# A change to a kernel

A Trainium2 kernel in Tile for eight cores. Each change is traced through the code before it is run; then its result is given, and at the end why.

## The inputs

From the reference program:

~~~python
D_MODEL = 1024
BATCH = 1
SEQ = 2048
DEPTH = 1
GRID_W = 64
HEAD_DIM = 64
ATTN_WIDTH = D_MODEL // 2
N_HEADS = ATTN_WIDTH // HEAD_DIM
N_KV_HEADS = max(1, N_HEADS // 4)
KV_WIDTH = N_KV_HEADS * HEAD_DIM
CONV_CH = D_MODEL - ATTN_WIDTH
CONV_GROUPS = 8
CONV_GROUP_DIM = CONV_CH // CONV_GROUPS
MIX_WIDTH = ATTN_WIDTH + CONV_CH
IN_COLS = ATTN_WIDTH + 2 * KV_WIDTH + 2 * CONV_CH
CONV_WIDTH = 31
FFN_CONV_WIDTH = 3
D_FF = (11 * D_MODEL // 4 + 127) // 128 * 128
ROPE_THETA = 10000.0
ROPE_FREQS = HEAD_DIM // 4
Q_BLOCK = 128
EPS = 1e-6
ALPHA = (2.0 * DEPTH) ** 0.25
BETA = (8.0 * DEPTH) ** -0.25
kernel_name = "hybrid_attn_conformer_convffn_deepnorm_adaln"
_first_inputs = setup_float32
_narrow_inputs = setup_float32
~~~

The reference program's inputs, by name, type and shape, before any split over the cores:

~~~text
x: bfloat16 [1, 2048, 1024]
c: bfloat16 [1, 1024]
w_ada: bfloat16 [1, 1024, 6144]
b_ada: bfloat16 [1, 6144]
w_in: bfloat16 [1, 1024, 1792]
q_norm_g: bfloat16 [1, 64]
k_norm_g: bfloat16 [1, 64]
conv_dw_w: bfloat16 [1, 31, 512]
conv_dw_b: bfloat16 [1, 512]
conv_ln_g: bfloat16 [1, 512]
conv_ln_b: bfloat16 [1, 512]
w_conv_pw2: bfloat16 [1, 512, 512]
attn_out_g: bfloat16 [1, 8, 64]
conv_out_g: bfloat16 [1, 8, 64]
w_o: bfloat16 [1, 1024, 1024]
ln1_g: bfloat16 [1, 1024]
ln1_b: bfloat16 [1, 1024]
w_up: bfloat16 [1, 1024, 5632]
ffn_dw_w: bfloat16 [1, 3, 5632]
ffn_dw_b: bfloat16 [1, 5632]
w_down: bfloat16 [1, 2816, 1024]
ln2_g: bfloat16 [1, 1024]
ln2_b: bfloat16 [1, 1024]
~~~

## The kernel

This version passes the check below. Lines that stand in the diff are not repeated here, as marked.

~~~python
# ... lines 1 to 3 stand in the diff
from concourse import libnrt, mybir
f32 = mybir.dt.float32
f32r = mybir.dt.float32r
bf = mybir.dt.bfloat16
AF = mybir.ActivationFunctionType
ALU = mybir.AluOpType
AX = mybir.AxisListType
PSUM = bass.MemoryType.PSUM
G8 = [list(range(8))]
EPS = 1e-6
ALPHA = 2.0 ** 0.25
def input_shard_spec():
    eight = ("core_a", "core_b", "hbm")
    return {"c": (None, eight), "w_ada": (None, eight, None)}
def _tables():
    s = 2048
    inv = (10000.0 ** (-np.arange(16, dtype=np.float32) / np.float32(16))).astype(np.float32)
    t = np.arange(s)
    ar = (t // 64).astype(np.float32)[:, None] * inv
    ac = (t % 64).astype(np.float32)[:, None] * inv
    ang = np.concatenate([ar, ar, ac, ac], 1)
    ang = np.concatenate([ang, ang], 1).T
    cs = np.stack([np.cos(ang), np.sin(ang)], 1).astype(np.float32)
    rt = np.zeros((128, 128), np.float32)
    for b in range(0, 128, 32):
        for d in range(16):
            rt[b + 16 + d, b + d] = -1.0
            rt[b + d, b + 16 + d] = 1.0
    bo = np.zeros((128, 128), np.float32)
    bo[:64, :64] = 1 / 64
    bo[64:, 64:] = 1 / 64
# ... lines 35 to 42 stand in the diff
    out = outs[0]
    PE, DVE, ACT, POOL, SP = nc.tensor, nc.vector, nc.scalar, nc.gpsimd, nc.sync
    pid = nc.partition_id()
    cs_np, const_np, mk_np = _tables()
    cs_d = nc.inline_tensor(cs_np)
    const_d = nc.inline_tensor(const_np)
# ... lines 49 to 65 stand in the diff
    e0 = E0.enter_context(tc.tile_pool(name="e0", bufs=1, side="right"))
    AT = ExitStack()
    at = AT.enter_context(tc.tile_pool(name="at", bufs=1))
    A_ = lambda shape, dt, name: at.tile(shape, dt, name=name)
# ... lines 70 to 144 stand in the diff
    DVE.tensor_scalar(se[:], se[:], 1.0, None, op0=ALU.add)
    sr = T([128, 1], f32, "sr")
    DVE.reciprocal(sr[:], se[:])
    sc = T([128, 1], f32, "sc")
    DVE.tensor_tensor(sc[:], cc_t[:], sr[:], op=ALU.mult)
    shl = T([128, 2], bf, "shl")
    DVE.tensor_copy(shl[:, 0:1], sc[:])
# ... lines 152 to 166 stand in the diff
        with tc.collective(replica_groups=G8, shared_outs=[allp[:]], sems=1) as cc:
# ... lines 168 to 277 stand in the diff
    with tc.collective(replica_groups=G8, shared_outs=[VA[:]], sems=1) as cc:
        cc.remote_dma_broadcast_einops(VA[:].rearrange("p r a b c -> p r (a b c)"),
                                       vown[:].rearrange("p a b c -> p (a b c)"),
                                       remote_sem=cc.sems[0], repeat="R p f -> S p R f")
# ... lines 282 to 369 stand in the diff
            cn = e3.tile([128, 256], bf, name="cn", tag="cn", bufs=2)
            DVE.tensor_tensor(cn[:], cen[:, g, :], rsb[:], op=ALU.mult)
            hn = e3.tile([128, 256], f32, name="hn", tag="hn", bufs=2)
# ... lines 373 to 466 stand in the diff
        cc.wait_inc(cc.sems[0], 16, acquire=[EG[:, 1:9, :]])
    DVE.tensor_copy(u2[:, :, 0], EG[:, bass.ds(pid, 1), 8:16].rearrange("p o f -> p (o f)"))
    DVE.tensor_copy(u2[:, :, 257], EG[:, bass.ds(pid + 2, 1), 0:8].rearrange("p o f -> p (o f)"))
    AT.close()
    E3.close()
    F = ExitStack()
    cpool = F.enter_context(tc.tile_pool(name="cp", bufs=1, side="right"))
    fs = F.enter_context(tc.tile_pool(name="fs", bufs=1))
    pf = F.enter_context(tc.tile_pool(name="ps2", bufs=1, space=PSUM))
# ... lines 476 to 481 stand in the diff
        for vg in range(2):
            SP.dma_start(out=wt[:, :, vg, :], in_=wup[:, :, vg * 2816 + ch * 256:vg * 2816 + ch * 256 + 256])
        for s in range(2):
            c = ch * 2 + s
            res = []
            for vg in (1, 0):
                pu = pf.tile([128, 512], f32, name="pu", tag="pu", bufs=4)
                for k in range(8):
                    PE.matmul(pu[:, 0:258], lhsT=wt[:, k, vg, s * 128:s * 128 + 128], rhs=u2[:, k, :], start=k == 0, stop=k == 7)
                ct = vg * 22 + c
                w = lambda i: fv[:, (i + 1) // 2, ((i + 1) % 2) * 44 + ct:((i + 1) % 2) * 44 + ct + 1]
                t = fs.tile([128, 256], f32, name="tc", tag="tc", bufs=4)
                ACT.activation(t[:], pu[:, 0:256], AF.Identity, bias=w(-1), scale=w(0))
                t2 = fs.tile([128, 256], f32, name="tc2", tag="tc2", bufs=4)
                DVE.scalar_tensor_tensor(t2[:], pu[:, 1:257], w(1), t[:], op0=ALU.mult, op1=ALU.add)
                t3 = fs.tile([128, 256], bf, name="tc3", tag="tc3", bufs=4)
                DVE.scalar_tensor_tensor(t3[:], pu[:, 2:258], w(2), t2[:], op0=ALU.mult, op1=ALU.add)
                res.append(t3)
# ... lines 500 to 526 stand in the diff
                r = arm.logical % 8
                base = arm.logical - r
                dst = libnrt.PhysicalAddress.from_phys(libnrt.logical_to_physical_core_id(base, arm.node_id_4),
                                                       node_id=arm.node_id_4)
                mask = libnrt.get_dma_mask_from_physical(arm.pa.phys, dst.phys)
                cc.remote_dma(C[:, r, :], zo[:], remote_sem=s, pid=dst.pnc, routing_id=dst.rid, dma_engine_mask=mask)
                if r == 0:
                    cc.wait_inc(s, 96, acquire=[C[:]])
        SP.dma_start(out=out[0].rearrange("(r t p) n -> t p r n", t=2, p=128)[qt], in_=C[:])
    CCS.close()
    F.close()
    E2.close()
    es.close()
~~~

## The check

Each version is built for the chip and then run in the instruction-level simulator with its race detector on. The run must end, and the outputs must be finite and agree with the reference within bounds. A version can fail by a data race, a semaphore race, a deadlock, NaN or inf, wrong values, a read of memory that it has not written, or a refusal by the build. The simulator fills memory that was never written with NaN and refuses most reads of bytes that still belong to an earlier tile. Tile gives a tile its slot at its first write; tiles of one tag take their slots in the order in which the code first writes them, while other ready work may be reordered; a deadlock over slots is found when the kernel is built.

## Change 1, to the kernel above

~~~diff
--- before.py
+++ after.py
@@ -1,3 +1,4 @@
+from contextlib import ExitStack
 import numpy as np
 import concourse.bass as bass
 import concourse.tile as tile
@@ -35,8 +36,8 @@
     mk = np.ones((8, 128, 2), np.float32)
     mk[0, :, 0] = 0
     mk[7, :, 1] = 0
-    consts = np.stack([np.eye(128, dtype=np.float32), rt, bo,
-                       np.full((128, 128), 1 / 512, np.float32), np.ones((128, 128), np.float32)], 1)
+    id32 = np.tile(np.eye(32, dtype=np.float32), (4, 1))
+    consts = np.concatenate([np.eye(128, dtype=np.float32), rt, bo, id32], 1)
     return np.ascontiguousarray(cs), np.ascontiguousarray(consts), mk
 def kernel(tc, ins, outs):
     nc = tc.nc
@@ -49,17 +50,17 @@
     mk_d = nc.inline_tensor(mk_np)
     x = ins["x"][0]
     w_in = ins["w_in"][0].rearrange("(k p) n -> p k n", p=128)
-    from contextlib import ExitStack
     es = ExitStack()
     pool = lambda name, **kw: es.enter_context(tc.tile_pool(name=name, **kw))
     P = pool("pers", bufs=1)
     WU = pool("wup", bufs=4)
     W = pool("work", bufs=2)
+    DR = es.enter_context(tc.tile_pool(name="dram", bufs=1, space=bass.MemoryType.DRAM))
     PS = ExitStack()
     ps = PS.enter_context(tc.tile_pool(name="ps1", bufs=1, space=PSUM))
     T = lambda shape, dt, name: P.tile(shape, dt, name=name)
-    def pa(name="pa", shape=(128, 512), dt=f32):
-        return ps.tile(list(shape), dt, name=name, tag="st", bufs=2)
+    def pb(name, shape=(128, 512), dt=f32):
+        return ps.tile(list(shape), dt, name=name, tag="b", bufs=3)
     E1 = ExitStack()
     e1 = E1.enter_context(tc.tile_pool(name="e1", bufs=1, side="right"))
     E0 = ExitStack()
@@ -70,75 +71,85 @@
     cc_t = T([128, 1], bf, "c_sb")
     SP.dma_start(out=cc_t[:], in_=ins["c"].rearrange("o p -> p o"))
     xo = T([128, 2, 1024], bf, "xo")
-    SP.dma_start(out=xo[:], in_=x[bass.ds(pid * 256, 256), :].rearrange("(t p) n -> p t n", p=128))
-    wada = e0.tile([128, 6144], bf, name="wada")
-    SP.dma_start(out=wada[:, 0:2048], in_=ins["w_ada"][0][:, 0:2048])
+    for t in range(2):
+        SP.dma_start(out=xo[:, t, :], in_=x[bass.ds(pid * 256 + t * 128, 128), :])
+    wada = e0.tile([128, 2048], bf, name="wada")
+    SP.dma_start(out=wada[:], in_=ins["w_ada"][0][:, 0:2048])
     xh = e0.tile([32, 1024], bf, name="xh")
-    ACT.dma_start(out=xh[0:16, :], in_=x[bass.ds(((pid + 7) % 8) * 256 + 240, 16), :])
-    ACT.dma_start(out=xh[16:32, :], in_=x[bass.ds(((pid + 1) % 8) * 256, 16), :])
-    cf = T([128, 5, 128], f32r, "cf")
-    POOL.dma_start(out=cf[:], in_=const_d[:, :, :])
-    ident, rotT, bones, ones512, ones = (cf[:, i, :] for i in range(5))
-    identb = T([128, 128], bf, "identb")
-    bonesb = T([128, 128], bf, "bonesb")
-    ones512b = T([128, 128], bf, "ones512b")
-    DVE.tensor_copy(identb[:], ident.bitcast(f32))
-    DVE.tensor_copy(ones512b[:], ones512.bitcast(f32))
-    DVE.tensor_copy(bonesb[:], bones.bitcast(f32))
-    wqk = e1.tile([128, 8, 640], f32r, name="wqk")
-    POOL.dma_start(out=wqk[:, :, 512:640], in_=w_in[:, :, 512:640])
-    for kv in range(2):
-        for j in range(4):
-            POOL.dma_start(out=wqk[:, :, j * 128 + kv * 64:j * 128 + kv * 64 + 64],
-                           in_=w_in[:, :, (kv * 4 + j) * 64:(kv * 4 + j) * 64 + 64])
+    SP.dma_start(out=xh[0:16, :], in_=x[bass.ds(((pid + 7) % 8) * 256 + 240, 16), :])
+    SP.dma_start(out=xh[16:32, :], in_=x[bass.ds(((pid + 1) % 8) * 256, 16), :])
+    cf = T([128, 416], f32r, "cf")
+    POOL.dma_start(out=cf[:], in_=const_d[:, :])
+    ident, rotT, bones, id32 = cf[:, 0:128], cf[:, 128:256], cf[:, 256:384], cf[:, 384:416]
+    wkv = e1.tile([128, 8, 256], bf, name="wkv")
+    SP.dma_start(out=wkv[:], in_=w_in[:, :, 512:768])
+    rows1 = e1.tile([128, 128], bf, name="rows1")
+    off = {"b_ada": 0, "q_norm_g": 48, "k_norm_g": 49}
+    SP.dma_start(out=rows1[0:48, :], in_=ins["b_ada"][0].rearrange("(r p) -> r p", p=128))
+    for n in ("q_norm_g", "k_norm_g"):
+        for kv in range(2):
+            SP.dma_start(out=rows1[off[n]:off[n] + 1, kv * 64:kv * 64 + 64], in_=ins[n][0:1, :])
     cs = A_([128, 2, 256], f32, "cs")
-    ACT.dma_start(out=cs[:], in_=cs_d[:, :, bass.ds(pid * 256, 256)])
+    SP.dma_start(out=cs[:], in_=cs_d[:, :, bass.ds(pid * 256, 256)])
     mk = T([128, 2], f32, "mk")
-    ACT.dma_start(out=mk[:], in_=mk_d[bass.ds(pid, 1), :, :].rearrange("o p f -> (o p) f"))
-    rows1 = e0.tile([128, 128], bf, name="rows1")
-    names = [("b_ada", 48), ("conv_dw_b", 4), ("conv_ln_g", 4), ("conv_ln_b", 4)]
-    off = {}
-    o = 0
-    for n, cnt in names:
+    SP.dma_start(out=mk[:], in_=mk_d[bass.ds(pid, 1), :, :].rearrange("o p f -> (o p) f"))
+    wqb = e1.tile([128, 8, 512], bf, name="wqb")
+    SP.dma_start(out=wqb[:], in_=w_in[:, :, 0:512])
+    o = 64
+    for n in ("conv_dw_b", "conv_ln_g", "conv_ln_b"):
         off[n] = o
-        ACT.dma_start(out=rows1[o:o + cnt, :], in_=ins[n][0].rearrange("(r p) -> r p", p=128))
-        o += cnt
+        SP.dma_start(out=rows1[o:o + 4, :].rearrange("r (c i) -> r c i", i=32),
+                     in_=ins[n][0].rearrange("(c r i) -> r c i", c=4, r=4))
+        o += 4
     off["attn_out_g"] = o
     for kv in range(2):
-        ACT.dma_start(out=rows1[o:o + 4, kv * 64:kv * 64 + 64], in_=ins["attn_out_g"][0, kv * 4:kv * 4 + 4, :])
+        SP.dma_start(out=rows1[o:o + 4, kv * 64:kv * 64 + 64], in_=ins["attn_out_g"][0, kv * 4:kv * 4 + 4, :])
     o += 4
     off["conv_out_g"] = o
-    ACT.dma_start(out=rows1[o:o + 4, :], in_=ins["conv_out_g"][0].rearrange("(r k) d -> r (k d)", k=2))
-    o += 4
-    for n in ("q_norm_g", "k_norm_g"):
-        off[n] = o
-        for kv in range(2):
-            ACT.dma_start(out=rows1[o:o + 1, kv * 64:kv * 64 + 64], in_=ins[n][0:1, :])
-        o += 1
-    nrow1 = o
-    rows2 = e0.tile([88, 2, 128], bf, name="rows2")
-    ACT.dma_start(out=rows2[0:44, 0, :], in_=ins["ffn_dw_b"][0].rearrange("(r p) -> r p", p=128))
-    for i, (a, b) in enumerate([(44, 0), (0, 1), (44, 1)]):
-        ACT.dma_start(out=rows2[a:a + 44, b, :], in_=ins["ffn_dw_w"][0, i, :].rearrange("(r p) -> r p", p=128))
-    cdw = e0.tile([31, 512], bf, name="cdw")
-    ACT.dma_start(out=cdw[:], in_=ins["conv_dw_w"][0])
-    SP.dma_start(out=wada[:, 2048:6144], in_=ins["w_ada"][0][:, 2048:6144])
-    wvg = e1.tile([128, 8, 1152], bf, name="wvg")
-    SP.dma_start(out=wvg[:, :, 0:128], in_=w_in[:, :, 640:768])
-    for i in range(2):
-        SP.dma_start(out=wvg[:, :, 128 + i * 512:640 + i * 512], in_=w_in[:, :, 768 + i * 512:1280 + i * 512])
-    gb = T([128, 4, 1024], bf, "gb")
-    for i, n in enumerate(("ln1_g", "ln1_b", "ln2_g", "ln2_b")):
-        SP.dma_start(out=gb[:, i, :], in_=ins[n][0].partition_broadcast(128))
+    SP.dma_start(out=rows1[o:o + 4, :], in_=ins["conv_out_g"][0].rearrange("(r k) d -> r (k d)", k=2))
+    nrow1 = o + 4
+    cdw = e1.tile([31, 512], bf, name="cdw")
+    SP.dma_start(out=cdw[:], in_=ins["conv_dw_w"][0])
+    wglu = e1.tile([128, 8, 1024], bf, name="wglu")
+    SP.dma_start(out=wglu[:, :, 0:512], in_=w_in[:, :, 768:1280])
+    SP.dma_start(out=wglu[:, :, 512:1024], in_=w_in[:, :, 1280:1792])
+    ACT.preload_act_table_set("natural_log_exp_and_others")
     epst = T([128, 1], f32, "epst")
     DVE.memset(epst[:], EPS)
     onet = T([128, 1], f32, "onet")
     DVE.memset(onet[:], 1.0)
     nhalf = T([128, 8], f32, "nhalf")
     POOL.memset(nhalf[:], -0.5)
+    ones512b = T([128, 128], bf, "ones512b")
+    DVE.memset(ones512b[:], 1 / 512)
+    vown = A_([128, 2, 2, 65], bf, "vown")
+    DVE.memset(vown[:, :, :, 64:65], 1.0)
+    mpad = A_([128, 2, 4, 65], f32r, "mpad")
+    DVE.memset(mpad[:].bitcast(f32), 0.0)
+    mB = A_([128, 2, 4], f32r, "mB")
+    KA = A_([128, 8, 256], f32r, "KA")
+    KB = A_([128, 8, 256], f32r, "KB")
+    POOL.memset(KA[64:128, :, :].bitcast(f32), 0.0)
+    POOL.memset(KA[64:65, :, :].bitcast(f32), -1.0)
+    POOL.memset(KB[0:64, :, :].bitcast(f32), 0.0)
+    POOL.memset(KB[0:1, :, :].bitcast(f32), -1.0)
     def rstd_small(dst, var, tmp, n=1, rows=128):
         DVE.tensor_scalar(tmp, var, EPS, None, op0=ALU.add)
         POOL.tensor_tensor(dst, tmp, nhalf[0:rows, 0:n], op=ALU.pow)
+    def stats_finish(st, rows=128):
+        mv = W.tile([128, 2], f32, name="mv")
+        DVE.bn_aggr(mv[0:rows, :], st[0:rows, :, :].rearrange("p a b -> p (a b)"))
+        ve = W.tile([128, 1], f32, name="ve")
+        rs = W.tile([128, 1], f32, name="rs")
+        rstd_small(rs[0:rows, :], mv[0:rows, 1:2], ve[0:rows, :], 1, rows)
+        nb = W.tile([128, 1], f32, name="nb")
+        DVE.scalar_tensor_tensor(nb[0:rows, :], mv[0:rows, 0:1], -1.0, rs[0:rows, :], op0=ALU.mult, op1=ALU.mult)
+        return mv, rs, nb
+    def ln_stats(src, rows=128):
+        st = W.tile([128, 2, 6], f32, name="st6")
+        for h in range(2):
+            DVE.bn_stats(st[0:rows, h, :], src[:, h * 512:h * 512 + 512])
+        return stats_finish(st, rows)
     se = T([128, 1], f32, "se")
     DVE.tensor_scalar(se[:], cc_t[:], -43.0, None, op0=ALU.max)
     ACT.activation(se[:], se[:], AF.Exp, scale=-1.0)
@@ -152,15 +163,12 @@
     DVE.tensor_tensor(shl[:, 1:2], sc[:], shl[:, 0:1], op=ALU.subtract)
     mod = T([128, 48], f32, "mod")
     vec = T([128, nrow1], f32, "vec")
-    pv = pa("pvec", (128, 128), bf)
-    PE.transpose(pv[:, 0:nrow1], rows1[0:nrow1, :], identb[0:nrow1, 0:nrow1])
-    DVE.tensor_copy(vec[:], pv[:, 0:nrow1])
-    for lo, hi in ((0, 16), (16, 48)):
+    identb = T([128, 128], bf, "identb")
+    def mod_stage(lo, hi, wsrc):
         n = hi - lo
-        pm = pa("pmod")
-        for m in range(lo, hi):
-            PE.matmul(pm[:, 2 * (m - lo):2 * (m - lo) + 2], lhsT=wada[:, m * 128:m * 128 + 128], rhs=shl[:],
-                      start=True, stop=True)
+        pm = pb("pmod")
+        for m in range(n):
+            PE.matmul(pm[:, 2 * m:2 * m + 2], lhsT=wsrc[:, m * 128:m * 128 + 128], rhs=shl[:], start=True, stop=True)
         part = T([128, n], f32, f"part{lo}")
         DVE.tensor_reduce(part[:], pm[:, 0:2 * n].rearrange("p (m t) -> p m t", t=2), axis=AX.X, op=ALU.add)
         allp = T([128, 8, n], f32, f"allp{lo}")
@@ -168,110 +176,83 @@
             cc.remote_dma_broadcast_einops(allp[:], part[:], remote_sem=cc.sems[0], repeat="R p f -> S p R f")
             cc.wait_inc(cc.sems[0], 16, acquire=[allp[:]])
         DVE.tensor_reduce(mod[:, lo:hi], allp[:].rearrange("p r m -> p m r"), axis=AX.X, op=ALU.add)
-        DVE.tensor_tensor(mod[:, lo:hi], mod[:, lo:hi], vec[:, off["b_ada"] + lo:off["b_ada"] + hi], op=ALU.add)
+        DVE.tensor_tensor(mod[:, lo:hi], mod[:, lo:hi], vec[:, lo:hi], op=ALU.add)
+    xn = e0.tile([128, 2, 1024], f32r, name="xn")
+    xhn = e0.tile([32, 1024], bf, name="xhn")
+    for t in range(2):
+        mv, rs, nb = ln_stats(xo[:, t, :])
+        ACT.activation(xn[:, t, :], xo[:, t, :], AF.Identity, bias=nb[:], scale=rs[:])
+    DVE.tensor_copy(identb[:], ident.bitcast(f32))
+    mod_stage(0, 16, wada)
+    pv = pb("pvec", (128, 128), bf)
+    PE.transpose(pv[:, 0:50], rows1[0:50, :], identb[0:50, 0:50])
+    DVE.tensor_copy(vec[:, 0:50], pv[:, 0:50])
+    mv, rs, nb = ln_stats(xh[:], 32)
+    DVE.tensor_scalar(xhn[:], xh[:], mv[0:32, 0:1], rs[0:32, :], op0=ALU.subtract, op1=ALU.mult)
     mod1 = T([128, 16], f32, "mod1")
     DVE.tensor_scalar(mod1[:, 0:8], mod[:, 8:16], 1.0, None, op0=ALU.add)
-    DVE.tensor_scalar(mod1[:, 8:16], mod[:, 32:40], 1.0, None, op0=ALU.add)
-    gate = T([128, 2, 1024], bf, "gate")
-    for gi in range(2):
-        for hf in range(2):
-            pg = pa("pgate")
-            for m in range(4):
-                dg = W.tile([128, 128], f32r, name="dg")
-                DVE.tensor_scalar(dg[:], ident.bitcast(f32),
-                                  mod[:, 16 + gi * 24 + hf * 4 + m:17 + gi * 24 + hf * 4 + m], None, op0=ALU.mult)
-                PE.matmul(pg[:, m * 128:m * 128 + 128], lhsT=ones, rhs=dg[:], start=True, stop=True)
-            ACT.copy(gate[:, gi, hf * 512:hf * 512 + 512], pg[:])
-    fv = T([128, 2, 88], f32, "fv")
-    for i in range(2):
-        pf = pa("pf", (128, 128), bf)
-        PE.transpose(pf[:, 0:88], rows2[:, i, :], identb[0:88, 0:88])
-        DVE.tensor_copy(fv[:, i, :], pf[:, 0:88])
-    cw = A_([128, 4, 31], bf, "cw")
-    for g in range(4):
-        pf = pa("pf", (128, 128), bf)
-        PE.transpose(pf[:, 0:31], cdw[:, g * 128:g * 128 + 128], identb[0:31, 0:31])
-        DVE.tensor_copy(cw[:, g, :], pf[:, 0:31])
-    def ln_stats(src, rows=128):
-        st = W.tile([128, 2, 6], f32, name="st6")
-        mv = W.tile([128, 2], f32, name="mv")
-        for h in range(2):
-            DVE.bn_stats(st[0:rows, h, :], src[:, h * 512:h * 512 + 512])
-        DVE.bn_aggr(mv[0:rows, :], st[0:rows, :, :].rearrange("p a b -> p (a b)"))
-        ve = W.tile([128, 1], f32, name="ve")
-        rs = W.tile([128, 1], f32, name="rs")
-        rstd_small(rs[0:rows, :], mv[0:rows, 1:2], ve[0:rows, :], 1, rows)
-        nb = W.tile([128, 1], f32, name="nb")
-        DVE.scalar_tensor_tensor(nb[0:rows, :], mv[0:rows, 0:1], -1.0, rs[0:rows, :], op0=ALU.mult, op1=ALU.mult)
-        return mv, rs, nb
-    xn = e0.tile([128, 3, 1024], f32r, name="xn")
-    POOL.memset(xn[:, 2, :].bitcast(f32), 0.0)
-    for t in range(3):
-        src, rows = (xo[:, t, :], 128) if t < 2 else (xh[:], 32)
-        mv, rs, nb = ln_stats(src, rows)
-        ACT.activation(xn[0:rows, t, :], src, AF.Identity, bias=nb[0:rows, :], scale=rs[0:rows, :])
+    wqk = e1.tile([128, 8, 640], f32r, name="wqk")
+    DVE.tensor_copy(wqk[:, :, 512:640], wkv[:, :, 0:128])
     u32 = e1.tile([128, 8, 256], f32r, name="u32")
     u16 = e1.tile([128, 8, 288], bf, name="u16")
     for d in range(8):
-        pt = pa("ptr")
+        pt = pb("ptr")
         dsl = slice(d * 128, d * 128 + 128)
         for t in range(2):
-            PE.transpose(pt[:, 16 + t * 128:144 + t * 128].bitcast(f32r), xn[:, t, dsl], ident)
-        PE.matmul(pt[:, 0:16], lhsT=xn[:, 2, dsl], rhs=ident[:, 0:16], start=True, stop=True)
-        PE.matmul(pt[:, 272:288], lhsT=xn[:, 2, dsl], rhs=ident[:, 16:32], start=True, stop=True)
-        ACT.activation(u32[:, d, :], pt[:, 16:272], AF.Identity, bias=mod[:, d:d + 1], scale=mod1[:, d:d + 1])
-        DVE.tensor_scalar(u16[:, d, :], pt[:, 0:288], mod1[:, d:d + 1], mod[:, d:d + 1], op0=ALU.mult, op1=ALU.add)
-    DVE.tensor_scalar(u16[:, :, 0:16], u16[:, :, 0:16], mk[:, 0:1], None, op0=ALU.mult)
-    DVE.tensor_scalar(u16[:, :, 272:288], u16[:, :, 272:288], mk[:, 1:2], None, op0=ALU.mult)
+            PE.transpose(pt[:, t * 128:128 + t * 128].bitcast(f32r), xn[:, t, dsl], ident)
+        if d % 3 < 2:
+            ACT.activation(u32[:, d, :], pt[:, 0:256], AF.Identity, bias=mod[:, d:d + 1], scale=mod1[:, d:d + 1])
+        else:
+            DVE.tensor_scalar(u32[:, d, :], pt[:, 0:256], mod1[:, d:d + 1], mod[:, d:d + 1], op0=ALU.mult, op1=ALU.add)
+    ph = pb("phalo", (128, 8, 32), bf)
+    for d in range(8):
+        PE.transpose(ph[:, d, :], xhn[:, d * 128:d * 128 + 128], identb[0:32, 0:32])
     E0.close()
     QW = ExitStack()
     qw = QW.enter_context(tc.tile_pool(name="qw", bufs=2, side="right"))
-    KA = A_([128, 8, 256], f32r, "KA")
-    KB = A_([128, 8, 256], f32r, "KB")
-    POOL.memset(KA[64:128, :, :].bitcast(f32), 0.0)
-    POOL.memset(KA[64:65, :, :].bitcast(f32), -1.0)
-    POOL.memset(KB[0:64, :, :].bitcast(f32), 0.0)
-    POOL.memset(KB[0:1, :, :].bitcast(f32), -1.0)
-    def qk(cols, nt, gname, dst):
+    wadb = qw.tile([128, 4096], bf, name="wadb", tag="wadb", bufs=1)
+    SP.dma_start(out=wadb[:], in_=ins["w_ada"][0][:, 2048:6144])
+    def qk(cols, nt, gname, dst, t1eng):
         n = nt * 256
-        pq = pa("pq")
+        pq = pb("pq")
         for j in range(nt):
             for k in range(8):
                 PE.matmul(pq[:, j * 256:j * 256 + 256], lhsT=wqk[:, k, cols + j * 128:cols + j * 128 + 128],
                           rhs=u32[:, k, :], start=k == 0, stop=k == 7)
-        sq = qw.tile([128, 512], f32r, name="sq")
-        qg = qw.tile([128, 512], f32r, name="qg")
+        sq = qw.tile([128, 512], f32r, name="sq", bufs=1)
+        qg = qw.tile([128, 512], f32r, name="qg", bufs=1)
         ACT.activation(sq[:, 0:n], pq[:, 0:n], AF.Square)
-        ACT.activation(qg[:, 0:n], pq[:, 0:n], AF.Copy, scale=vec[:, off[gname]:off[gname] + 1])
-        pms = pa("pms")
+        og = off[gname]
+        DVE.tensor_scalar(qg[:, 0:n], pq[:, 0:n], vec[:, og:og + 1], None, op0=ALU.mult)
+        pms = pb("pms")
         PE.matmul(pms[:, 0:n], lhsT=bones, rhs=sq[:, 0:n], start=True, stop=True)
-        lg = qw.tile([128, 512], f32, name="lg")
+        lg = qw.tile([128, 512], f32, name="lg", bufs=1)
         ACT.activation(lg[:, 0:n], pms[:, 0:n], AF.Ln, bias=epst[:])
         ACT.activation(lg[:, 0:n], lg[:, 0:n], AF.Exp, scale=-0.5)
-        pr = ps.tile([128, 512], f32, name="prot", tag="a", bufs=1)
+        pr = pb("prot")
         PE.matmul(pr[:, 0:n], lhsT=rotT, rhs=qg[:, 0:n], start=True, stop=True)
         v3 = lambda ap: ap[:, 0:n].rearrange("p (j t) -> p j t", t=256)
         cosb = cs[:, 0:1, :].to_broadcast([128, nt, 256])
         sinb = cs[:, 1:2, :].to_broadcast([128, nt, 256])
-        t1 = qw.tile([128, 512], f32, name="t1")
-        t2 = qw.tile([128, 512], f32, name="t2")
-        POOL.tensor_tensor(v3(t1), v3(qg[:].bitcast(f32)), cosb, op=ALU.mult)
+        t1 = qw.tile([128, 512], f32, name="t1", bufs=1)
+        t2 = qw.tile([128, 512], f32, name="t2", bufs=1)
+        t1eng.tensor_tensor(v3(t1), v3(qg[:].bitcast(f32)), cosb, op=ALU.mult)
         DVE.tensor_tensor(v3(t2), v3(pr), sinb, op=ALU.mult)
         DVE.tensor_tensor(t2[:, 0:n], t2[:, 0:n], t1[:, 0:n], op=ALU.add)
         DVE.tensor_tensor(dst, t2[:, 0:n], lg[:, 0:n], op=ALU.mult)
     kown = A_([128, 256], f32r, "kown")
-    qk(512, 1, "k_norm_g", kown[:])
+    qk(512, 1, "k_norm_g", kown[:], DVE)
     with tc.collective(replica_groups=G8, shared_outs=[KA[0:64, :, :], KB[64:128, :, :]], sems=1) as cc:
         cc.remote_dma_broadcast_einops(KA[0:64, :, :], kown[0:64, :], remote_sem=cc.sems[0], repeat="R p f -> S p R f")
         cc.remote_dma_broadcast_einops(KB[64:128, :, :], kown[64:128, :], remote_sem=cc.sems[0],
                                        repeat="R p f -> S p R f")
         cc.wait_inc(cc.sems[0], 32, acquire=[KA[0:64, :, :], KB[64:128, :, :]])
-    vown = A_([128, 2, 2, 65], bf, "vown")
-    DVE.memset(vown[:, :, :, 64:65], 1.0)
+    for d2 in range(4):
+        DVE.tensor_copy(u16[:, 2 * d2:2 * d2 + 2, 16:272], u32[:, 2 * d2:2 * d2 + 2, :].bitcast(f32))
     for t in range(2):
-        pvv = pa("pvv")
+        pvv = pb("pvv")
         for k in range(8):
-            PE.matmul(pvv[:, 0:128], lhsT=u16[:, k, 16 + t * 128:144 + t * 128], rhs=wvg[:, k, 0:128],
+            PE.matmul(pvv[:, 0:128], lhsT=u16[:, k, 16 + t * 128:144 + t * 128], rhs=wkv[:, k, 128:256],
                       start=k == 0, stop=k == 7)
         DVE.tensor_copy(vown[:, t, :, 0:64], pvv[:, 0:128].rearrange("p (v d) -> p v d", v=2))
     VA = A_([128, 8, 2, 2, 65], bf, "VA")
@@ -282,88 +263,141 @@
         cc.wait_inc(cc.sems[0], 16, acquire=[VA[:]])
     qa = A_([128, 4, 256], f32r, "qa")
     qb = A_([128, 4, 256], f32r, "qb")
+    for j in range(4):
+        for kv in range(2):
+            POOL.tensor_copy(wqk[:, :, j * 128 + kv * 64:j * 128 + kv * 64 + 64],
+                             wqb[:, :, (kv * 4 + j) * 64:(kv * 4 + j) * 64 + 64])
     for jj in range(2):
-        qk(jj * 256, 2, "q_norm_g", qa[:, jj * 2:jj * 2 + 2, :].rearrange("p j t -> p (j t)"))
+        qk(jj * 256, 2, "q_norm_g", qa[:, jj * 2:jj * 2 + 2, :].rearrange("p j t -> p (j t)"), POOL)
         ACT.copy(qb[:, jj * 2:jj * 2 + 2, :], qa[:, jj * 2:jj * 2 + 2, :].bitcast(f32))
+    ht = qw.tile([128, 8, 32], bf, name="ht", tag="ht", bufs=1)
+    b3 = lambda ap: ap.unsqueeze(2).to_broadcast([128, 8, 32])
+    DVE.tensor_tensor(ht[:], ph[:], b3(mod1[:, 0:8]), op=ALU.mult)
+    DVE.tensor_tensor(ht[:], ht[:], b3(mod[:, 0:8]), op=ALU.add)
+    DVE.tensor_scalar(u16[:, :, 0:16], ht[:, :, 0:16], mk[:, 0:1], None, op0=ALU.mult)
+    DVE.tensor_scalar(u16[:, :, 272:288], ht[:, :, 16:32], mk[:, 1:2], None, op0=ALU.mult)
     hT = A_([128, 4, 288], bf, "hT")
     for g in range(4):
-        pa_ = pa("pga")
-        pg_ = ps.tile([128, 512], f32, name="pgg", tag="a", bufs=1)
+        pa_ = pb("pga")
+        pg_ = ps.tile([128, 512], f32, name="pgg", tag="pv", bufs=1)
         for half, dst in ((1, pg_), (0, pa_)):
             for k in range(8):
-                c0 = 128 + half * 512 + g * 128
-                PE.matmul(dst[:, 0:288], lhsT=wvg[:, k, c0:c0 + 128], rhs=u16[:, k, :], start=k == 0, stop=k == 7)
+                c0 = half * 512 + g * 128
+                PE.matmul(dst[:, 0:288], lhsT=wglu[:, k, c0:c0 + 128], rhs=u16[:, k, :], start=k == 0, stop=k == 7)
         sg = qw.tile([128, 288], f32, name="sg")
         DVE.tensor_scalar(sg[:], pg_[:, 0:288], -43.0, None, op0=ALU.max)
         ACT.activation(sg[:], sg[:], AF.Exp, scale=-1.0)
         ACT.activation(sg[:], sg[:], AF.Ln, bias=onet[:])
         ACT.activation(sg[:], sg[:], AF.Exp, scale=-1.0)
         DVE.tensor_tensor(hT[:, g, :], pa_[:, 0:288], sg[:], op=ALU.mult)
+    pv = pb("pvec2", (128, 128), bf)
+    PE.transpose(pv[:, 0:nrow1 - 64], rows1[64:nrow1, :], identb[64:nrow1, 64:nrow1])
+    DVE.tensor_copy(vec[:, 64:nrow1], pv[:, 0:nrow1 - 64])
+    cw = A_([128, 4, 31], bf, "cw")
+    for g in range(4):
+        pf = pb("pfc", (128, 128), bf)
+        PE.transpose(pf[:, 0:31], cdw[:, g * 128:g * 128 + 128], identb[0:31, 0:31])
+        DVE.tensor_copy(cw[:, g, :], pf[:, 0:31])
+    id32b = T([128, 32], bf, "id32b")
+    DVE.tensor_copy(id32b[:], id32.bitcast(f32))
+    bonesb = T([128, 128], bf, "bonesb")
+    DVE.tensor_copy(bonesb[:], bones.bitcast(f32))
+    dgw = A_([128, 4, 31, 32], bf, "dgw")
+    for g in range(4):
+        POOL.tensor_tensor(dgw[:, g], id32b[:].unsqueeze(1).to_broadcast([128, 31, 32]),
+                           cw[:, g, :].unsqueeze(2).to_broadcast([128, 31, 32]), op=ALU.mult)
+    mod_stage(16, 48, wadb)
+    DVE.tensor_scalar(mod1[:, 8:16], mod[:, 32:40], 1.0, None, op0=ALU.add)
+    gcol = T([128, 2, 8], f32r, "gcol")
+    DVE.tensor_copy(gcol[:, 0, :], mod[:, 16:24])
+    DVE.tensor_copy(gcol[:, 1, :], mod[:, 40:48])
+    pgt = pb("pgt", (16, 128))
+    PE.transpose(pgt[:].bitcast(f32r), gcol[:].rearrange("p a b -> p (a b)"), ident)
+    grow = T([16, 128], bf, "grow")
+    ACT.copy(grow[:], pgt[:])
+    gdram = DR.tile([16, 128], bf, name="gdram")
+    SP.dma_start(out=gdram[:], in_=grow[:])
+    gate = T([128, 2, 1024], bf, "gate")
+    SP.dma_start(out=gate[:].rearrange("p a b -> p (a b)"),
+                 in_=gdram[:].rearrange("a b -> (a b)").partition_broadcast(128))
     QW.close()
     E1.close()
     E2 = ExitStack()
     e2 = E2.enter_context(tc.tile_pool(name="e2", bufs=1, side="right"))
     E3 = ExitStack()
     e3 = E3.enter_context(tc.tile_pool(name="e3", bufs=1, side="right"))
+    wpw = e3.tile([128, 4, 512], bf, name="wpw")
+    for c in range(4):
+        SP.dma_start(out=wpw[32 * c:32 * c + 32, :, :],
+                     in_=ins["w_conv_pw2"][0, 128 * c:128 * c + 128, :].rearrange("(r i) n -> i r n", i=32))
     wo = e2.tile([128, 8, 1024], bf, name="wo")
     wo_d = ins["w_o"][0]
     for kv in range(2):
         SP.dma_start(out=wo[kv * 64:kv * 64 + 64, 0:4, :],
                      in_=wo_d[kv * 256:kv * 256 + 256, :].rearrange("(j d) n -> d j n", d=64))
     SP.dma_start(out=wo[:, 4:8, :], in_=wo_d[512:1024, :].rearrange("(k p) n -> p k n", p=128))
-    wpw = e3.tile([128, 4, 512], bf, name="wpw")
-    SP.dma_start(out=wpw[:], in_=ins["w_conv_pw2"][0].rearrange("(k p) n -> p k n", p=128))
+    gb = e2.tile([128, 4, 1024], bf, name="gb")
+    for i, n in enumerate(("ln1_g", "ln1_b", "ln2_g", "ln2_b")):
+        SP.dma_start(out=gb[:, i, :], in_=ins[n][0].partition_broadcast(128))
+    rows2 = e3.tile([88, 2, 128], bf, name="rows2")
+    SP.dma_start(out=rows2[0:44, 0, :], in_=ins["ffn_dw_b"][0].rearrange("(r p) -> r p", p=128))
+    for i, (a, b) in enumerate([(44, 0), (0, 1), (44, 1)]):
+        SP.dma_start(out=rows2[a:a + 44, b, :], in_=ins["ffn_dw_w"][0, i, :].rearrange("(r p) -> r p", p=128))
     wd0 = e2.tile([128, 11, 1024], bf, name="wd0")
     wdd = ins["w_down"][0].rearrange("(k p) n -> p k n", p=128)
+    SP.dma_start(out=wd0[:], in_=wdd[:, 0:11, :])
+    for k in range(8):
+        POOL.tensor_tensor(wo[:, k, :], wo[:, k, :], gate[:, 0, :], op=ALU.mult)
     mixT = T([128, 8, 256], bf, "mixT")
-    mpad = A_([128, 2, 4, 65], f32r, "mpad")
-    DVE.memset(mpad[:].bitcast(f32), 0.0)
-    mB = A_([128, 2, 4], f32r, "mB")
-    def smax(qt):
+    def smax(qt, jp):
         qs = slice(qt * 128, qt * 128 + 128)
-        m4 = W.tile([128, 4, 2, 4], f32, name="m4")
-        for j in range(4):
+        m4 = W.tile([128, 2, 2, 4], f32, name="m4")
+        for ji in range(2):
+            j = jp * 2 + ji
             for ch in range(4):
                 mx = ps.tile([128, 2, 512], f32, name="mx", tag="mx", bufs=2)
                 PE.matmul(mx[:, 0, :], lhsT=qa[0:64, j, qs],
                           rhs=KA[0:64, ch * 2:ch * 2 + 2, :].rearrange("p r t -> p (r t)"), start=True, stop=True)
                 PE.matmul(mx[:, 1, :], lhsT=qb[64:128, j, qs],
                           rhs=KB[64:128, ch * 2:ch * 2 + 2, :].rearrange("p r t -> p (r t)"), start=True, stop=True)
-                DVE.tensor_reduce(m4[:, j, :, ch], mx[:], axis=AX.X, op=ALU.max)
-        DVE.tensor_reduce(mpad[:, qt, :, 64], m4[:, :, 0, :], axis=AX.X, op=ALU.max)
-        DVE.tensor_reduce(mB[:, qt, :], m4[:, :, 1, :], axis=AX.X, op=ALU.max)
-        pmx = ps.tile([128, 4, 128], f32, name="pmx", tag="a", bufs=1)
-        for j in range(4):
-            PE.matmul(pmx[0:65, j, :], lhsT=mpad[:, qt, j, :], rhs=ident, start=True, stop=True)
-        ACT.copy(qa[64:65, :, qs], pmx[64:65, :, :])
-        pmy = ps.tile([128, 4, 128], f32, name="pmy", tag="a", bufs=1)
-        for j in range(4):
-            PE.matmul(pmy[0:1, j, :], lhsT=mB[:, qt, j:j + 1], rhs=ident, start=True, stop=True)
-        ACT.copy(qb[0:1, :, qs], pmy[0:1, :, :])
-    def conv():
-        hc = e3.tile([128, 4, 256], bf, name="hc")
-        for g in range(4):
-            dgw = e3.tile([128, 31, 128], bf, name="dgw", tag="dgw", bufs=1)
-            POOL.tensor_tensor(dgw[:], identb[:].unsqueeze(1).to_broadcast([128, 31, 128]),
-                               cw[:, g, :].unsqueeze(2).to_broadcast([128, 31, 128]), op=ALU.mult)
-            pc = pa("pc")
-            for t in range(31):
-                PE.matmul(pc[:, 0:256], lhsT=dgw[:, t, :], rhs=hT[:, g, 1 + t:257 + t], start=t == 0, stop=t == 30)
-            ACT.activation(hc[:, g, :], pc[:, 0:256], AF.Identity, bias=vec[:, off["conv_dw_b"] + g:off["conv_dw_b"] + g + 1])
-        pmu = pa("pmu")
+                DVE.tensor_reduce(m4[:, ji, :, ch], mx[:], axis=AX.X, op=ALU.max)
+        js = slice(jp * 2, jp * 2 + 2)
+        DVE.tensor_reduce(mpad[:, qt, js, 64], m4[:, :, 0, :], axis=AX.X, op=ALU.max)
+        DVE.tensor_reduce(mB[:, qt, js], m4[:, :, 1, :], axis=AX.X, op=ALU.max)
+        pmx = pb("pmx", (128, 4, 128))
+        for ji in range(2):
+            PE.matmul(pmx[0:65, ji, :], lhsT=mpad[:, qt, jp * 2 + ji, :], rhs=ident, start=True, stop=True)
+        for ji in range(2):
+            PE.matmul(pmx[0:1, 2 + ji, :], lhsT=mB[:, qt, jp * 2 + ji:jp * 2 + ji + 1], rhs=ident, start=True, stop=True)
+        ACT.copy(qa[64:65, js, qs], pmx[64:65, 0:2, :])
+        DVE.tensor_copy(qb[0:1, js, qs], pmx[0:1, 2:4, :])
+    hc = e3.tile([128, 4, 256], bf, name="hc")
+    def conv_mm():
+        pc = [pb("pc0"), pb("pc1"), pb("pc2"), ps.tile([128, 512], f32, name="pc3", tag="pv", bufs=1)]
+        for t in range(31):
+            for c in range(4):
+                for r in range(4):
+                    PE.matmul(pc[r][32 * c:32 * c + 32, 0:256], lhsT=dgw[32 * r:32 * r + 32, c, t, :],
+                              rhs=hT[32 * r:32 * r + 32, c, 1 + t:257 + t], start=t == 0, stop=t == 30,
+                              tile_position=(32 * r, 32 * c))
+        for r in range(4):
+            ACT.activation(hc[:, r, :], pc[r][:, 0:256], AF.Identity,
+                           bias=vec[:, off["conv_dw_b"] + r:off["conv_dw_b"] + r + 1])
+    def conv_rest():
+        pmu = pb("pmu")
         for g in range(4):
             PE.matmul(pmu[:, 0:256], lhsT=ones512b[:], rhs=hc[:, g, :], start=g == 0, stop=g == 3)
         cen = e3.tile([128, 4, 256], bf, name="cen")
         csq = e3.tile([128, 4, 256], bf, name="csq")
         for g in range(4):
             DVE.tensor_tensor(cen[:, g, :], hc[:, g, :], pmu[:, 0:256], op=ALU.subtract)
-        ACT.activation(csq[:], cen[:], AF.Square)
-        pva = pa("pva")
+        POOL.tensor_tensor(csq[:], cen[:], cen[:], op=ALU.mult)
+        pva = pb("pva")
         for g in range(4):
             PE.matmul(pva[:, 0:256], lhsT=ones512b[:], rhs=csq[:, g, :], start=g == 0, stop=g == 3)
-        rs = e3.tile([128, 256], f32, name="rsc", tag="rsc", bufs=2)
+        rs = e3.tile([128, 256], f32, name="rsc", tag="rsc", bufs=1)
         ACT.activation(rs[:], pva[:, 0:256], AF.Ln, bias=epst[:])
-        rsb = e3.tile([128, 256], bf, name="rsb", tag="rsb", bufs=2)
+        rsb = e3.tile([128, 256], bf, name="rsb", tag="rsb", bufs=1)
         ACT.activation(rsb[:], rs[:], AF.Exp, scale=-0.5)
         hs = e3.tile([128, 4, 256], bf, name="hs")
         for g in range(4):
@@ -373,94 +407,130 @@
             og, ob = off["conv_ln_g"] + g, off["conv_ln_b"] + g
             DVE.tensor_scalar(hn[:], cn[:], vec[:, og:og + 1], vec[:, ob:ob + 1], op0=ALU.mult, op1=ALU.add)
             sg = e3.tile([128, 256], f32, name="sgc", tag="sgc", bufs=2)
-            DVE.tensor_scalar(sg[:], hn[:], -43.0, None, op0=ALU.max)
+            POOL.tensor_scalar(sg[:], hn[:], -43.0, None, op0=ALU.max)
             ACT.activation(sg[:], sg[:], AF.Exp, scale=-1.0)
             ACT.activation(sg[:], sg[:], AF.Ln, bias=onet[:])
             ACT.activation(sg[:], sg[:], AF.Exp, scale=-1.0)
-            DVE.tensor_tensor(hs[:, g, :], hn[:], sg[:], op=ALU.mult)
+            POOL.tensor_tensor(hs[:, g, :], hn[:], sg[:], op=ALU.mult)
         for g in range(4):
-            pw = pa("ppw")
+            pw = pb("ppw")
             for k in range(4):
                 PE.matmul(pw[:, 0:256], lhsT=wpw[:, k, g * 128:g * 128 + 128], rhs=hs[:, k, :], start=k == 0, stop=k == 3)
+            yw = e3.tile([128, 256], bf, name="yw", tag="yw", bufs=2)
+            ACT.copy(yw[:], pw[:, 0:256])
             sq = e3.tile([128, 256], bf, name="sqw", tag="sqw", bufs=2)
-            ACT.activation(sq[:], pw[:, 0:256], AF.Square)
-            pms = ps.tile([128, 512], f32, name="pmsw", tag="a", bufs=1)
+            POOL.tensor_tensor(sq[:], yw[:], yw[:], op=ALU.mult)
+            pms = pb("pmsw")
             PE.matmul(pms[:, 0:256], lhsT=bonesb[:], rhs=sq[:], start=True, stop=True)
             lg = e3.tile([128, 256], f32, name="lgw", tag="lgw", bufs=2)
             ACT.activation(lg[:], pms[:, 0:256], AF.Ln, bias=epst[:])
             ACT.activation(lg[:], lg[:], AF.Exp, scale=-0.5)
             og = off["conv_out_g"] + g
-            DVE.scalar_tensor_tensor(mixT[:, 4 + g, :], pw[:, 0:256], vec[:, og:og + 1], lg[:], op0=ALU.mult, op1=ALU.mult)
-    def attend(qt):
+            DVE.scalar_tensor_tensor(mixT[:, 4 + g, :], yw[:], vec[:, og:og + 1], lg[:], op0=ALU.mult, op1=ALU.mult)
+    ots = {}
+    def attend(qt, jp):
         qs = slice(qt * 128, qt * 128 + 128)
-        ot = W.tile([128, 4, 2, 64], bf, name="ot")
-        for kv in range(2):
-            KK, qq = (KA, qa) if kv == 0 else (KB, qb)
-            po = ps.tile([128, 4, 65], f32, name="po", tag="pv", bufs=1)
-            for kt in range(16):
-                pst = ps.tile([128, 512], f32, name="pst", tag="st", bufs=2)
-                PE.matmul(pst[:], lhsT=KK[:, kt // 2, (kt % 2) * 128:(kt % 2) * 128 + 128],
-                          rhs=qq[:, :, qs], start=True, stop=True)
-                pt = W.tile([128, 512], bf, name="pT", tag="pT", bufs=6)
-                ACT.activation(pt[:], pst[:], AF.Exp, scale=0.125)
-                for j in range(4):
-                    PE.matmul(po[:, j, :], lhsT=pt[:, j * 128:j * 128 + 128], rhs=VA[:, kt // 2, kt % 2, kv, :],
-                              start=(kt == 0 and j == 0), stop=(kt == 15 and j == 3), skip_group_check=True)
-            osb = W.tile([128, 4, 65], f32, name="osb")
-            DVE.tensor_copy(osb[:], po[:])
-            sq = W.tile([128, 4, 65], f32, name="osq")
-            POOL.tensor_tensor(sq[:], osb[:], osb[:], op=ALU.mult)
-            ss = W.tile([128, 4], f32, name="oss")
-            DVE.tensor_reduce(ss[:], sq[:, :, 0:64], axis=AX.X, op=ALU.add)
-            l2 = W.tile([128, 4], f32, name="ol2")
-            DVE.tensor_scalar(l2[:], sq[:, :, 64], EPS, None, op0=ALU.mult)
-            DVE.scalar_tensor_tensor(ss[:], ss[:], 1 / 64, l2[:], op0=ALU.mult, op1=ALU.add)
-            rr = W.tile([128, 4], f32, name="orr")
-            POOL.tensor_tensor(rr[:], ss[:], nhalf[:, 0:4], op=ALU.pow)
-            DVE.tensor_tensor(ot[:, :, kv, :], osb[:, :, 0:64], rr[:].unsqueeze(2).to_broadcast([128, 4, 64]), op=ALU.mult)
-        for j in range(4):
-            ptt = ps.tile([128, 128], bf, name="ptt", tag="a", bufs=1)
-            PE.transpose(ptt[:], ot[:, j, :, :].rearrange("p v d -> p (v d)"), identb[:])
+        js = slice(jp * 2, jp * 2 + 2)
+        po = ps.tile([128, 2, 2, 65], f32, name="po", tag="pv", bufs=1)
+        pts = {}
+        LAG = 2
+        for kt in range(16 + LAG):
+            if kt < 16:
+                pst = pb("pst")
+                for kv, (KK, qq) in enumerate(((KA, qa), (KB, qb))):
+                    PE.matmul(pst[:, kv * 256:kv * 256 + 256], lhsT=KK[:, kt // 2, (kt % 2) * 128:(kt % 2) * 128 + 128],
+                              rhs=qq[:, js, qs], start=True, stop=True)
+                pt = W.tile([128, 2, 2, 128], bf, name="pT", tag="pT", bufs=6)
+                ACT.activation(pt[:].rearrange("p a b c -> p (a b c)"), pst[:], AF.Exp, scale=0.125)
+                pts[kt] = pt
+            if kt >= LAG:
+                k2 = kt - LAG
+                pt = pts.pop(k2)
+                for kv in range(2):
+                    for ji in range(2):
+                        PE.matmul(po[:, kv, ji, :], lhsT=pt[:, kv, ji, :], rhs=VA[:, k2 // 2, k2 % 2, kv, :],
+                                  start=(k2 == 0 and kv == 0 and ji == 0), stop=(k2 == 15 and kv == 1 and ji == 1),
+                                  skip_group_check=True)
+        osb = W.tile([128, 2, 2, 65], f32, name="osb")
+        DVE.tensor_copy(osb[:], po[:])
+        sq = W.tile([128, 2, 2, 65], f32, name="osq")
+        POOL.tensor_tensor(sq[:], osb[:], osb[:], op=ALU.mult)
+        ss = W.tile([128, 2, 2], f32, name="oss")
+        DVE.tensor_reduce(ss[:], sq[:, :, :, 0:64], axis=AX.X, op=ALU.add)
+        l2 = W.tile([128, 2, 2], f32, name="ol2")
+        DVE.tensor_scalar(l2[:], sq[:, :, :, 64], EPS, None, op0=ALU.mult)
+        DVE.scalar_tensor_tensor(ss[:], ss[:], 1 / 64, l2[:], op0=ALU.mult, op1=ALU.add)
+        rr = W.tile([128, 2, 2], f32, name="orr")
+        POOL.tensor_tensor(rr[:].rearrange("p a b -> p (a b)"), ss[:].rearrange("p a b -> p (a b)"), nhalf[:, 0:4], op=ALU.pow)
+        ot = W.tile([128, 2, 2, 64], bf, name="ot")
+        DVE.tensor_tensor(ot[:].rearrange("p j v d -> p v j d"), osb[:, :, :, 0:64],
+                          rr[:].unsqueeze(3).to_broadcast([128, 2, 2, 64]), op=ALU.mult)
+        for ji in range(2):
+            j = jp * 2 + ji
+            ptt = pb("ptt", (128, 128), bf)
+            PE.transpose(ptt[:], ot[:, ji, :, :].rearrange("p v d -> p (v d)"), identb[:])
             og = off["attn_out_g"] + j
             DVE.tensor_scalar(mixT[:, j, qs], ptt[:], vec[:, og:og + 1], None, op0=ALU.mult)
     x1 = T([128, 2, 1024], bf, "x1")
     u2 = T([128, 8, 258], bf, "u2")
+    def res_ln(psum, resid, gi, dst):
+        y = W.tile([128, 1024], f32, name="y", bufs=1)
+        st = W.tile([128, 2, 6], f32, name="st6")
+        for h in range(2):
+            hs_ = slice(h * 512, h * 512 + 512)
+            DVE.scalar_tensor_tensor(y[:, hs_], resid[:, hs_], ALPHA, psum[:, h, :], op0=ALU.mult, op1=ALU.add)
+            DVE.bn_stats(st[:, h, :], y[:, hs_])
+        mv, rs, nb = stats_finish(st)
+        xb = W.tile([128, 1024], bf, name="xb", bufs=1)
+        ACT.activation(xb[:, 0:512], y[:, 0:512], AF.Identity, bias=nb[:], scale=rs[:])
+        DVE.tensor_scalar(xb[:, 512:1024], y[:, 512:1024], mv[:, 0:1], rs[:], op0=ALU.subtract, op1=ALU.mult)
+        for h in (1, 0):
+            hs_ = slice(h * 512, h * 512 + 512)
+            DVE.tensor_tensor(xb[:, hs_], xb[:, hs_], gb[:, gi, hs_], op=ALU.mult)
+            DVE.tensor_tensor(dst[:, hs_], xb[:, hs_], gb[:, gi + 1, hs_], op=ALU.add)
     def post(qt):
         qs = slice(qt * 128, qt * 128 + 128)
         pw = ps.tile([128, 2, 512], f32, name="pwo", tag="mx", bufs=2)
         for n in range(2):
-            for k in range(8):
-                PE.matmul(pw[:, n, :], lhsT=mixT[:, k, qs], rhs=wo[:, k, n * 512:n * 512 + 512], start=k == 0, stop=k == 7)
-        y = W.tile([128, 1024], f32, name="y", bufs=1)
-        DVE.tensor_tensor(y[:], pw[:].rearrange("p a b -> p (a b)"), gate[:, 0, :], op=ALU.mult)
-        DVE.scalar_tensor_tensor(y[:], xo[:, qt, :], ALPHA, y[:], op0=ALU.mult, op1=ALU.add)
-        mv, rs, nb = ln_stats(y[:])
-        xb = W.tile([128, 1024], bf, name="xb", bufs=1)
-        ACT.activation(xb[:], y[:], AF.Identity, bias=nb[:], scale=rs[:])
-        DVE.tensor_tensor(xb[:], xb[:], gb[:, 0, :], op=ALU.mult)
-        DVE.tensor_tensor(x1[:, qt, :], xb[:], gb[:, 1, :], op=ALU.add)
+            for k in (4, 5, 6, 7, 0, 1, 2, 3):
+                PE.matmul(pw[:, n, :], lhsT=mixT[:, k, qs], rhs=wo[:, k, n * 512:n * 512 + 512], start=k == 4, stop=k == 3)
+        res_ln(pw, xo[:, qt, :], 0, x1[:, qt, :])
         mv, rs, nb = ln_stats(x1[:, qt, :])
         x2 = W.tile([128, 1024], bf, name="x2", bufs=1)
-        ACT.activation(x2[:], x1[:, qt, :], AF.Identity, bias=nb[:], scale=rs[:])
+        ACT.activation(x2[:, 0:512], x1[:, qt, 0:512], AF.Identity, bias=nb[:], scale=rs[:])
+        DVE.tensor_scalar(x2[:, 512:1024], x1[:, qt, 512:1024], mv[:, 0:1], rs[:], op0=ALU.subtract, op1=ALU.mult)
         for d in range(8):
-            ptt = ps.tile([128, 128], bf, name="ptt", tag="a", bufs=1)
+            ptt = pb("ptt", (128, 128), bf)
             PE.transpose(ptt[:], x2[:, d * 128:d * 128 + 128], identb[:])
-            DVE.tensor_scalar(u2[:, d, 1 + qt * 128:129 + qt * 128], ptt[:], mod1[:, 8 + d:9 + d], mod[:, 24 + d:25 + d],
-                              op0=ALU.mult, op1=ALU.add)
-    smax(0)
-    conv()
-    smax(1)
-    attend(0)
+            dst = u2[:, d, 1 + qt * 128:129 + qt * 128]
+            if d % 2:
+                DVE.tensor_scalar(dst, ptt[:], mod1[:, 8 + d:9 + d], mod[:, 24 + d:25 + d], op0=ALU.mult, op1=ALU.add)
+            else:
+                ACT.activation(dst, ptt[:], AF.Identity, bias=mod[:, 24 + d:25 + d], scale=mod1[:, 8 + d:9 + d])
+    EG = T([128, 10, 16], bf, "EG")
+    POOL.memset(EG[:], 0.0)
+    smax(0, 0)
+    conv_mm()
+    smax(0, 1)
+    attend(0, 0)
+    conv_rest()
+    smax(1, 0)
+    attend(0, 1)
+    smax(1, 1)
     post(0)
-    attend(1)
+    attend(1, 0)
+    attend(1, 1)
+    ACT.preload_act_table_set("gelu_and_others")
+    fv = T([128, 2, 88], f32, "fv")
+    for i in range(2):
+        pf = pb("pf", (128, 128), bf)
+        PE.transpose(pf[:, 0:88], rows2[:, i, :], identb[0:88, 0:88])
+        DVE.tensor_copy(fv[:, i, :], pf[:, 0:88])
     post(1)
     PS.close()
-    SP.dma_start(out=wd0[:], in_=wdd[:, 0:11, :])
     ed = T([128, 2, 8], bf, "ed")
     DVE.tensor_copy(ed[:, 0, :], u2[:, :, 1])
     DVE.tensor_copy(ed[:, 1, :], u2[:, :, 256])
-    EG = T([128, 10, 16], bf, "EG")
-    POOL.memset(EG[:], 0.0)
     with tc.collective(replica_groups=G8, shared_outs=[EG[:, 1:9, :]], sems=1) as cc:
         cc.remote_dma_broadcast_einops(EG[:, 1:9, :], ed[:].rearrange("p a b -> p (a b)"), remote_sem=cc.sems[0],
                                        repeat="R p f -> S p R f")
@@ -476,6 +546,12 @@
     wup = ins["w_up"][0].rearrange("(k p) n -> p k n", p=128)
     wd1 = fs.tile([128, 11, 1024], bf, name="wd1")
     SP.dma_start(out=wd1[:], in_=wdd[:, 11:22, :])
+    Cs = [cpool.tile([128, 8, 1024], bf, name=f"C{qt}") for qt in range(2)]
+    wds = lambda k: (wd0, wd1)[k // 11][:, k % 11, :]
+    for k in range(22):
+        POOL.tensor_tensor(wds(k), wds(k), gate[:, 1, :], op=ALU.mult)
+        if k in (11, 15):
+            POOL.memset(Cs[(k - 11) // 4][:], 0.0)
     act = fs.tile([128, 22, 256], bf, name="act")
     for ch in range(11):
         wt = WU.tile([128, 8, 2, 256], bf, name="wu", tag="wu", bufs=4)
@@ -500,27 +576,17 @@
             ge = fs.tile([128, 256], bf, name="ge", tag="ge", bufs=2)
             ACT.activation(ge[:], res[0][:], AF.Gelu)
             DVE.tensor_tensor(act[:, c, :], ge[:], res[1][:], op=ALU.mult)
-    Cs = [cpool.tile([128, 8, 1024], bf, name=f"C{qt}") for qt in range(2)]
-    for C in Cs:
-        POOL.memset(C[:], 0.0)
     CCS = ExitStack()
     cc = CCS.enter_context(tc.collective(replica_groups=G8, shared_outs=[C[:] for C in Cs], sems=2))
     outq = []
     for qt in range(2):
         pd = pf.tile([128, 2, 512], f32, name="pd", tag="pd", bufs=2)
-        for k in range(22):
-            for n in range(2):
-                PE.matmul(pd[:, n, :], lhsT=act[:, k, qt * 128:qt * 128 + 128], rhs=(wd0, wd1)[k // 11][:, k % 11, n * 512:n * 512 + 512],
+        for n in range(2):
+            for k in range(22):
+                PE.matmul(pd[:, n, :], lhsT=act[:, k, qt * 128:qt * 128 + 128], rhs=wds(k)[:, n * 512:n * 512 + 512],
                           start=k == 0, stop=k == 21)
-        y = W.tile([128, 1024], f32, name="y", bufs=1)
-        DVE.tensor_tensor(y[:], pd[:].rearrange("p a b -> p (a b)"), gate[:, 1, :], op=ALU.mult)
-        DVE.scalar_tensor_tensor(y[:], x1[:, qt, :], ALPHA, y[:], op0=ALU.mult, op1=ALU.add)
-        mv, rs, nb = ln_stats(y[:])
-        xb = W.tile([128, 1024], bf, name="xb", bufs=1)
-        ACT.activation(xb[:], y[:], AF.Identity, bias=nb[:], scale=rs[:])
-        DVE.tensor_tensor(xb[:], xb[:], gb[:, 2, :], op=ALU.mult)
         zo = fs.tile([128, 1024], bf, name="zo", tag="zo", bufs=2)
-        DVE.tensor_tensor(zo[:], xb[:], gb[:, 3, :], op=ALU.add)
+        res_ln(pd, x1[:, qt, :], 2, zo[:])
         C, s = Cs[qt], cc.sems[qt]
         if True:
             for arm in tc.SwitchCoreId([mybir.EngineType.Pool], n=512):
~~~

### Trace

1. Hunks in diff order, without judgement.
   - Constants: `consts` becomes 416 columns (eye, rt, bo, id32). `cf` shrinks, and `ident`, `rotT`, `bones`, `id32` are slices of it.
   - Pools: a DRAM pool appears. PSUM helper `pa` (tag "st", 2) becomes `pb` (tag "b", 3); tag "a" goes, while "mx" and "pv" stay.
   - Loads: nearly all move to SP. `wkv`, `wqb`, `wglu` are bf16, `rows1` has a new row layout, and `wada` is split in two.
   - Memsets move up; `stats_finish` is split from `ln_stats`.
   - Modulation: the loop over (0,16), (16,48) becomes `mod_stage`, and the writes of `vec` move.
   - Transposes to `u32`, the halo through `ph`, and `qk` with an engine argument.
   - GLU, `cw`, `dgw`, second `mod_stage`, and gate through `gdram`.
   - Weights: `wo` and `wd` are multiplied by gate in place; `gb` and `rows2` move.
   - `smax` and `attend` are reshaped by head pair, and `conv` becomes `conv_mm` and `conv_rest`; `res_ln` and a new call order follow.
   - FFN tail: `Cs` is cleared early, and the down projection's loops are swapped.

2. PSUM count. Tag "b" takes 3 banks, "pv" 1, and "mx" 2 × [128, 2, 512] f32 = 4. The sum is 8 of 8, so it fits.

3. `cf`. `const_d[:, :]` is [128, 416], and the slices 0:128, 128:256, 256:384, 384:416 cover it. The POOL DMA casts f32 to f32r, and the Trainium skill (DMA: Bandwidth & Descriptors) says a float32r destination always casts and that a cast needs GpSimd's queue. The queue is right.

4. `rows1`. Rows 0..47 are b_ada, 48 q_norm_g, 49 k_norm_g. From 64: conv_dw_b 64..67, conv_ln_g 68..71, conv_ln_b 72..75, attn_out_g 76..79, conv_out_g 80..83, so `nrow1` = 84. The first transpose reads 0:50 and the second 64:84. Rows 50..63 are never read, so this layout leaves no hole in the data read.

5. `mod_stage` and `vec`. Does every read of `vec` follow its write? The function ends with `DVE.tensor_tensor(mod[:, lo:hi], mod[:, lo:hi], vec[:, lo:hi], op=ALU.add)`. The old text wrote `DVE.tensor_copy(vec[:], pv[:, 0:nrow1])` before its loop. That block is removed. The new text, in order:
   - `vec = T([128, nrow1], f32, "vec")`, which allocates only;
   - `identb = T(...)`, then the definition of `mod_stage`;
   - `xn`, `xhn`, `ln_stats`, two activations;
   - `DVE.tensor_copy(identb[:], ident.bitcast(f32))`;
   - `mod_stage(0, 16, wada)`;
   - `pv = pb("pvec", ...)`, `PE.transpose(pv[:, 0:50], ...)`, `DVE.tensor_copy(vec[:, 0:50], pv[:, 0:50])`.

   The call runs its body at once in Python, so with lo = 0 and hi = 16 the add that reads `vec[:, 0:16]` is traced before any instruction writes `vec`.

6. Can reordering rescue it? Dependencies come from the traced access order. The copy into `vec[:, 0:50]` comes after the add on the same bytes, so it is a write after a read and must wait for it. Both are also DVE instructions. No earlier statement writes `vec`: `T` only calls `P.tile`, and the moved memsets touch `epst`, `onet`, `nhalf`, `ones512b`, `vown`, `mpad`, `KA`, `KB`. The first add therefore has no producer for its last operand on any schedule. At that point `vec` has had no first write, so it has no slot by a write either.

7. Consequence. If the read executes, its bytes have never been written as `vec`. Under NaN fill, `mod[:, 0:16]` would be NaN, then `mod1`, `u32` and all that follows. The read itself comes before any such result. The second call, `mod_stage(16, 48, wadb)`, comes after the copy of 0:50 and reads 16..47, which is covered.

8. Halo slot. `ph` holds one "b" bank from its transposes until `ht`, past the k and both q calls of `qk`. Inside one `qk`, `pq` is freed by the Square and the `qg` product, leaving two slots for `pms` and `pr` among `pq`, `pms`, `pr`. `pr` needs `qg`, which already requires the `pq` reads. With slots taken from the free pool there is no cycle.

9. `conv_mm`. `pc` takes three "b" banks plus "pv". Row tile r writes only bank `pc[r]`, at partitions 32c..32c+31. The Trainium skill (PSUM) warns that different row tiles must not access one bank at once, and here each row tile has its own bank. For t = 0, c = 0 and r = 0..3, four banks start; t = 15 accumulates; t = 30 stops. `start` on c = 1 clears quadrant 1 only, leaving quadrant 0's sums intact.

10. Channel order of the convolution. Output partition 32c+i of `pc[r]` is channel 128c+32r+i. `conv_dw_b` loaded as "(c r i) -> r c i" gives row r, column 32c+i, and `wpw` puts row 128c+32r+i at partition 32c+i, index r. They agree.

11. `attend`. With LAG = 2, kt = 0 and 1 only produce. At kt = 2 item 0 is consumed, and at kt = 17 item 15. At most three `pT` are live against 6. `po` starts once, at k2 = 0, kv = 0, ji = 0; the later column groups of that bank find clear bits and overwrite, which is the idiom the Trainium skill gives for groups sharing a bank.

12. Gate. `gcol` [128, 16] transposes to `pgt` [16, 128]. Rows 0..7 are the first gate and 8..15 the second, so the flat broadcast matches `gate[:, 2, 1024]`. The reload from `gdram` is a tracked read after write. POOL scales `wo` and `wds(k)`, all in SBUF, before the matmuls that read them, so no PSUM operand reaches POOL there.

13. `res_ln` and the tail. `post` starts at k = 4 and stops at k = 3, the first and last of its order. `pd` runs k = 0..21 for each n in its own bank. `Cs` is cleared before the collective is entered.

14. Weighing. Steps 2 to 4 and 8 to 13 close. Step 5 does not: the bias add of the first modulation stage reads `vec[:, 0:16]` ahead of its only writer, on every schedule. NaN downstream would be a later effect, and a refusal of the read while building is a lesser possibility. The forecast is failure by a read of memory that was never written.

Verdict before the run: it reads memory that it has not written, or goes out of bounds (chance of passing: 3 in 100).

### Result

The version read memory that it had not written, or went out of bounds.

~~~text
concourse.bass_interp.WorkerFailure: Worker process crashed during simulation: 1 (exit code 1), 3 (exit code 1), 5 (exit code 1), 7 (exit code 1), 8 (exit code 1)
Worker 1 raised RuntimeError: Attempt to read data for sbuf tensor vec_196 (id: 32) accessed memory that's uninitialized
(The other workers' errors are in this exception's `raised`, and on stderr.)
~~~

## Trying a fix

Step 5 found this fault. Worker 1's refused sbuf tensor vec_196 is `vec`, whose columns 0:16 the bias add inside `mod_stage(0, 16, wada)` reads. The repair must put the `pvec` transpose and copy ahead of that call; the later `vec` readers printed already follow their copies.

~~~diff
--- before.py
+++ after.py
@@ -184,8 +184,8 @@
         ACT.activation(xn[:, t, :], xo[:, t, :], AF.Identity, bias=nb[:], scale=rs[:])
     DVE.tensor_copy(identb[:], ident.bitcast(f32))
-    mod_stage(0, 16, wada)
     pv = pb("pvec", (128, 128), bf)
     PE.transpose(pv[:, 0:50], rows1[0:50, :], identb[0:50, 0:50])
     DVE.tensor_copy(vec[:, 0:50], pv[:, 0:50])
+    mod_stage(0, 16, wada)
     mv, rs, nb = ln_stats(xh[:], 32)
     DVE.tensor_scalar(xhn[:], xh[:], mv[0:32, 0:1], rs[0:32, :], op0=ALU.subtract, op1=ALU.mult)
~~~

The copy now writes `vec[:, 0:50]` before the add reads columns 0:16, and `identb` is already filled. `pvec` needs one of the three "b" banks and gives it back after its copy, so `pmod` gains no cycle. No total of banks or bytes changes. The remaining risk is a second fault that the early stop hid, in the reshaped convolution, attention or tail; the trace found none there. Chance of passing: 86 in 100.

The patched version passed the check.

The pass confirms that `vec[:, 0:50]` has its writer ahead of the first modulation stage and the check reports no second fault behind the stop; the patched version was not run on a chip. The patch cures the fault by moving one call, and gives up no part of the change. No hunk was tested alone.

## Why change 1 failed

The rule is from the code and the checker: most reads must follow a write of the same bytes as the same tile, and between a read and a write of the same bytes of a tile, such as these two, program order decides which is first. Before the change, `DVE.tensor_copy(vec[:], pv[:, 0:nrow1])` stood ahead of the loop that held the add.

A chip would be harmed too (not run): the emitted order has the add use whatever SBUF held, and `mod` then spoils `mod1` and `u32`.

The trace in hindsight. The forecast was right. Step 5 decided it, by running `mod_stage` at its call and finding the read ahead of the copy. Step 6 ruled out a rescue by reordering, and step 7 placed the read ahead of any NaN. These three hold. The recount agrees: 3 + 1 + 4 PSUM banks, `nrow1` 84, three live `pT`.

Step 8 leaned on how the builder hands out slots. The patched version keeps that code and builds, which settles the slot doubt for the build. Its pass also leaves the convolution, gate and tail of steps 9 to 13 unfaulted in the simulator.

To carry over. When straight-line code is turned into a helper and its calls are placed anew, list every tile that the helper's body reads and find the write of those columns above each call, the first call most of all.
